# A change to a kernel

A Trainium2 kernel in raw Bass. Each change is traced through the code before it is run; then its result is given, and at the end why.

## The inputs

From the reference program:

~~~python
D_MODEL = 1024
BATCH = 1
SEQ = 1024
DEPTH = 1
D_MIX = D_MODEL
SB_HEAD_DIM = 64
D_SB = D_MIX // 2
SB_HEADS = D_SB // SB_HEAD_DIM
BLOCK_Q = 128
D_LRU = D_MIX // 4
LRU_BLOCKS = 4
LRU_BLOCK = D_LRU // LRU_BLOCKS
LRU_CONV_WIDTH = 4
LRU_C = 8.0
D_CONF = D_MIX // 4
CONF_CONV_WIDTH = 31
D_IN = 3 * D_SB + 2 * D_LRU + 2 * D_CONF
N_GROUPS = 4
EXPERTS_PER_GROUP = 8
N_EXPERTS = N_GROUPS * EXPERTS_PER_GROUP
TOP_K_FINE = 2
D_EXPERT = D_MODEL // 2
MOE_BLOCK = 256
EPS = 1e-6
DEPTH_2 = 2
GRID_W = 64
CTX_LEN = 256
DEEPNORM_ALPHA = (2 * DEPTH_2) ** 0.25
DEEPNORM_BETA = (8 * DEPTH_2) ** -0.25
LN_EPS = 1e-6
N_EVEN = (DEPTH_2 + 1) // 2
N_ODD = DEPTH_2 // 2
GLA_HEADS = 4
GLA_DK = 64
GLA_DV = 128
GLA_QK_W = GLA_HEADS * GLA_DK
GLA_V_W = GLA_HEADS * GLA_DV
GLA_GATE_RANK = 16
GLA_TAU = 16.0
GLA_CHUNK = 64
MLA_HEADS = 8
MLA_NOPE = 64
MLA_ROPE = 32
MLA_V = 64
MLA_Q_RANK = 256
MLA_KV_RANK = 128
MLA_V_W = MLA_HEADS * MLA_V
MLA_SCALE = (MLA_NOPE + MLA_ROPE) ** -0.5
def setup_inputs(seed=0):
    out = dict(first_inputs(seed))
    for name, value in second_inputs(seed + 1).items():
        if name != "x":
            out[name + "_2"] = value
    return out
def setup_inputs(seed=0):
    import zlib
    import numpy as np
    out = dict(_drawn_inputs(seed))
    spreads = {}
    factors = {'k_norm_g': 2.785,
     'lru_ba': 8.0,
     'lru_bx': 6.201,
     'conf_ln_b': 4.255,
     'conf_pw_b': 2.903,
     'ctx_2': 8.0,
     'c_ctx_2': 4.153,
     'ada_b_2': 5.148,
     'gla_b_2': 8.0,
     'gla_norm_g_2': 8.0,
     'mla_q_norm_g_2': 8.0,
     'mla_w_uq_2': 6.905,
     'mla_kv_norm_g_2': 8.0,
     'sgu_b_2': 4.841}
    for name, (base, spread) in spreads.items():
        noise = np.random.default_rng([zlib.crc32(name.encode()), seed]).standard_normal(out[name].shape)
        drawn = base * np.exp(spread * noise) if base else spread * noise
        out[name] = jnp.asarray(drawn.astype(out[name].dtype))
    for name, factor in factors.items():
        out[name] = (out[name] * factor).astype(out[name].dtype)
    return out
~~~

## The kernel

This version passes the check below. Parts that the changes do not touch are left out, as marked.

~~~python
from contextlib import ExitStack
import concourse.bass as bass
from concourse import mybir
F32 = mybir.dt.float32
F32R = mybir.dt.float32r
I32 = mybir.dt.int32
U32 = mybir.dt.uint32
ALU = mybir.AluOpType
ACT = mybir.ActivationFunctionType
AX = mybir.AxisListType.X
ADD, SUB, MUL, MAX, MIN = ALU.add, ALU.subtract, ALU.mult, ALU.max, ALU.min
EPS = 1e-6
# ... lines 13 to 16 left out
    def up(self, *key):
        self.n += self.step
        assert not Signal.settled or self.count[key] == self.n, (self.sem, key)
        self.count[key] = self.n
        return self.sem, self.step
    def at(self, *key):
        return self.sem, self.count[key] if Signal.settled else self.count.get(key, 0)
# ... lines 24 to 26 left out
    def up(self, *key):
        return self.base.up(self.stage, *key)
    def at(self, *key):
        return self.base.at(self.stage, *key)
# ... lines 31 to 42 left out
    def wait_ge(self, sem, value):
        if value > self.had.get(id(sem), 0):
            self.had[id(sem)] = value
            self.e.wait_ge(sem, value)
    def then(self, ins, sig, *key):
        ins.then_inc(*sig.up(*key))
        self.wait_ge(*sig.at(*key))
class Ring:
    def __init__(self, banks):
        self.banks, self.bank, self.before, self.empty = banks, {}, {}, {}
        self.start()
    def start(self):
        self.at, self.held = {}, {}
    def take(self, key, order):
        n = self.at.get(order, 0)
        self.at[order] = n + 1
        return self.take_bank(key, order[n % len(order)])
    def take_bank(self, key, b):
        self.bank[key] = b
        self.before[key] = self.held.get(b)
        self.held[b] = key
        return self.banks[b]
    def ps(self, *key):
        return self.banks[self.bank[key]]
    def emptied(self, *key):
        return self.empty.get(self.before[key], [])
    def frees(self, key, *counts):
        self.empty[key] = list(counts)
# ... lines 71 to 74 left out
NT = 8
D = 1024
CAP = 128
NEXP = 32
NOV = 15
NBLK = NEXP + NOV
# ... lines 81 to 86 left out
    same = (s // 64) == (t // 64)
# ... lines 88 to 117 left out
def build(nc, A, out):
    constants_at = {}
    at = 0
# ... lines 121 to 127 left out
    with ctx:
        MEM = ctx.enter_context(nc.sbuf_tensor("mem", [128, 401 * K4 // 2], F32))
        mem_at = nc.sbuf_base - 401 * K4 * 2
        CS = ctx.enter_context(nc.sbuf_tensor("cst", [128, NC - 256], F32))
        SM = ctx.enter_context(nc.sbuf_tensor("small", [128, 540], F32))
        PSM = ctx.enter_context(nc.psum_tensor("psm", [128, 8, 512], F32))
        PB = Ring([PSM[:, i, :] for i in range(8)])
        banks = PB.banks
        sigs = []
        def sig(name, step=1):
            sigs.append(Signal(ctx.enter_context(nc.semaphore(name)), step))
            return sigs[-1]
        def load(name):
            return sig(name, 16)
        def mem(kb, shape, p=128):
            n = 1
            for s in shape:
                n *= s
            o = round(kb * K4)
            ap = MEM[0:p, o:o + n]
            if len(shape) == 2:
                ap = ap.rearrange("p (a b) -> p a b", a=shape[0])
            if len(shape) == 3:
                ap = ap.rearrange("p (a b c) -> p a b c", a=shape[0], b=shape[1])
            return ap
# ... lines 153 to 158 left out
        def cst(name):
            o, n = constants_at[name]
            return CS[:, o:o + n]
        small_at = [0]
        def small(n):
            o = small_at[0]
            small_at[0] += n
            assert small_at[0] <= 540, small_at
            return SM[:, o:o + n]
        def mm(p, o, l, r, start, stop):
            return p.e.matmul(o, l, r, start=start, stop=stop, skip_group_check=True)
# ... lines 170 to 174 left out
        def take(p, *key, order=ALL):
            ps = PB.take(key, order)
            for count in PB.emptied(*key):
                p.wait_ge(*count)
            return ps
        def take_bank(p, b, *key):
            ps = PB.take_bank(key, b)
            for count in PB.emptied(*key):
                p.wait_ge(*count)
            return ps
# ... lines 185 to 194 left out
        X = mem(0, [NT, D])
        W0, W1, W2 = 64, 80, 96
        TB = 184.5
        xs = A["x"][0].rearrange("(t p) d -> p t d", p=128)
        class Pieces:
# ... lines 200 to 209 left out
            def rows(self, kb, srcs, R, n):
# ... lines 211 to 231 left out
            def frees(self, i, count):
                self.free[i] = count
# ... lines 234 to 243 left out
            def split_vector(self, p, i):
                kb, _, R, n = self.pieces[i]
                w = R // 2 * n
                p.wait_ge(*self.landed(i))
                for q in range(2):
                    h, l = self.halves(kb, w, q)
                    p.wait_ge(*self.hi_done.at(i, q))
                    p.e.tensor_tensor(l, mem(kb + 8, [R * n])[:, w * q:w * q + w], h.bitcast(F32), SUB
                                      ).then_inc(*self.lo_done.up(i, q))
        slot_in = {kb: load(f"slot{kb}_in") for kb in (64, 72, 80, 88, 96, 104, 112, 128, 144, 147, 160)}
        def piece(kb, src, col, n=256):
# ... lines 255 to 267 left out
        rs8 = small(8)
        nb8 = small(8)
        sq8 = small(8)
        def bn_row(p, s, i, src, *key):
            b = bnb[:, 12 * (i % 2):12 * (i % 2) + 12]
            p.e.bn_stats(b[:, 0:6], src[:, 0:512])
            p.then(p.e.bn_stats(b[:, 6:12], src[:, 512:1024]), s, "bn", i, *key)
            p.e.bn_aggr(mvv[:, i, :], b).then_inc(*s.up("mv", i, *key))
        class Turned:
# ... lines 277 to 356 left out
            def split_vector(self, p):
                p.wait_ge(*self.dve.at("norm", self.n // 2 * 2 - 1))
                for q, c, m in self.blocks():
                    s_ = slice(512 * q, 512 * q + 128 * m)
                    src, h, l = PB.ps(self.name, q, c)[:, 0:128 * m], self.dst.hi[c][:, s_], self.dst.lo[c][:, s_]
                    if self.shift is not None and c % 2:
                        self.mod_vector(p, q, c, m)
                    p.wait_ge(*self.act.at("hi", q, c))
                    if self.shift is None:
                        o = p.e.scalar_tensor_tensor(l, src, self.scale[:, c:c + 1], h.bitcast(F32), MUL, SUB)
                    else:
                        o = p.e.tensor_tensor(l, src, h.bitcast(F32), SUB)
                    o.then_inc(*self.dve.up("lo", q, c))
                    PB.frees((self.name, q, c), self.dve.at("lo", q, c))
# ... lines 371 to 374 left out
        rows = mem(150, [256])
        ct = small(94)
        ctv = ct.rearrange("p (j r) -> p j r", j=2)
        XRP = mem(160, [2, 1027])
# ... lines 379 to 418 left out
            p.e.tensor_copy(ct, PB.ps("rows")[:, 0:94]).then_inc(*pro_dve.up("ct"))
            PB.frees(("rows",), pro_dve.at("ct"))
        HT2 = two_rows(32, 0, T)
        n1 = Turned("norm1", NT, lambda i: X[:, i, :], False, HT2, g1, None)
# ... lines 423 to 623 left out
        def lru_scalar(p):
# ... lines 625 to 630 left out
            for j in range(2):
                LT = XRP[:, j, 0:1024]
# ... lines 633 to 655 left out
        def lru_vector(p):
# ... lines 657 to 672 left out
            for j in range(2):
                LT = XRP[:, j, 0:1024]
# ... lines 675 to 680 left out
                    p.e.scalar_tensor_tensor(LT[:, s0], LT[:, s0], 2.0, LTM, MUL, MUL).then_inc(*lru_dve.up("one", j, half))
# ... lines 682 to 788 left out
                    p.e.tensor_tensor(CA[:, j, s0], CA[:, j, s0], CQ[:, j, :], MUL).then_inc(*conf_dve.up("silu", half, j))
# ... lines 790 to 805 left out
        zero = small(1)
        zrow = mem(44, [512])
        ysl = nc.dram_tensor("ysl", [NBLK * 128, D], F32).ap()
        ysl_zero, wo_in = load("ysl_zero"), [load("wo0_in"), load("wo1_in")]
# ... lines 810 to 814 left out
        wo_act, wo_dve, wo_pe = [Later(x, "wo") for x in (at_act, at_dve, at_pe)]
# ... lines 816 to 856 left out
        def keys_tensor(p, s):
            hp, qt = ITEMS[s]
            n = 128 * qt + 128
            for c in range(1 + qt // 4):
# ... lines 861 to 864 left out
                for h in range(2):
                    q0 = 64 * h
# ... lines 867 to 948 left out
        def split_wo_scalar(p, j):
            wo_hi_free(p, j)
            p.wait_ge(*wo_in[j // 4].at(4 * (j // 4) + 3))
            p.e.activation(WH[j], WO[j], ACT.Copy).then_inc(*wo_act.up(j))
        def split_wo_vector(p, j):
            p.wait_ge(*wo_act.at(j))
            p.wait_ge(*wo_in[j // 4].at(4 * (j // 4) + 3))
            p.e.tensor_tensor(WL[j], WO[j], WH[j].bitcast(F32), SUB).then_inc(*wo_dve.up(j))
        def attention_vector(p, conf):
            p.e.memset(zero, 0.0).then_inc(*at_dve.up("zero"))
# ... lines 959 to 962 left out
            p.wait_ge(*at_dve.at("zero"))
# ... lines 964 to 973 left out
        def left_vector(p, s):
# ... lines 975 to 978 left out
            for h in range(2):
                keep = KP[s % 3][:, h, 0:n][:, ::-1]
                p.e.tensor_tensor_scan(keep, keep, zero.broadcast_to([128, n]), 1.0, MUL, ADD).then_inc(*at_dve.up("left", s, h))
        def weighted_vector(p, s):
# ... lines 983 to 985 left out
            if hp == 3:
                p.wait_ge(*ysl_zero.at(NBLK - 1))
# ... lines 988 to 1005 left out
        on_pe, on_act, on_dve = sig("on_pe"), sig("on_act"), sig("on_dve")
        def yt(j):
            return YT[:, j, :] if j < 4 else YB[:, j - 4, :] if j < 6 else YC[:, j - 6, :]
        def out_norm_tensor(p, half):
            for t, (j0, j1) in enumerate(GROUPS):
# ... lines 1011 to 1014 left out
                last.then_inc(*on_pe.up("sum", half, t))
        def out_norm_scalar(p, half):
            s0 = slice(512 * half, 512 * half + 512)
            for t, (j0, j1) in enumerate(GROUPS):
# ... lines 1019 to 1022 left out
                if half:
                    p.wait_ge(*on_pe.at("sum", 0, t))
# ... lines 1025 to 1029 left out
            for t, (j0, j1) in enumerate(GROUPS):
                for j in range(j0, j1):
                    p.wait_ge(*on_dve.at("y", half, j))
                    p.e.activation(YH[j][:, s0], yt(j)[:, s0], ACT.Copy).then_inc(*on_act.up("hi", half, j))
        def out_rsqrt(p, half, t):
            j0, j1 = GROUPS[t]
            p.wait_ge(*on_pe.at("sum", half, t))
            rsqrt(p, NR[3 * half + t], PB.ps("on", half, t), 128 * (j1 - j0), on_act, half, t).then_inc(*on_act.up("r", half, t))
            PB.frees(("on", half, t), on_act.at("ln", half, t))
        def out_norm_vector(p, half):
            s0 = slice(512 * half, 512 * half + 512)
            for t, (j0, j1) in enumerate(GROUPS):
                p.wait_ge(*on_act.at("r", half, t))
                for j in range(j0, j1):
                    y = yt(j)[:, s0]
                    p.e.scalar_tensor_tensor(y, y, ctv[:, j % 2, ONG + j // 2:ONG + j // 2 + 1], NR[3 * half + t], MUL, MUL
                                             ).then_inc(*on_dve.up("y", half, j))
            for t, (j0, j1) in enumerate(GROUPS):
                for j in range(j0, j1):
                    p.wait_ge(*on_act.at("hi", half, j))
                    p.e.tensor_tensor(YL[j][:, s0], yt(j)[:, s0], YH[j][:, s0].bitcast(F32), SUB).then_inc(*on_dve.up("lo", half, j))
        def w_out_tensor(p):
            out_norm_tensor(p, 0)
            p.wait_ge(*wo_dve.at(7))
            for i in range(NT):
                p.wait_ge(*on_dve.at("lo", i // 4, 3))
                for q in range(2):
# ... lines 1057 to 1059 left out
                    last.then_inc(*wo_pe.up(i, q))
# ... lines 1061 to 1067 left out
        def w_out_vector(p):
# ... lines 1069 to 1071 left out
            for i in range(NT):
                p.wait_ge(*x_in[i].at("again"))
                for q in range(2):
                    s_ = slice(512 * q, 512 * q + 512)
                    p.wait_ge(*wo_pe.at(i, q))
                    p.e.tensor_tensor(X[:, i, s_], PB.ps("wo", i, q), X[:, i, s_], ADD).then_inc(*wo_dve.up("x", i, q))
# ... lines 1078 to 1156 stand in the diff
            p.wait_ge(*n2_act.at("rs"))
            p.wait_ge(*g2_in.at())
# ... lines 1159 to 1168 stand in the diff
                    PB.frees(("h2", q, c), n2_dve.at("t", q, c))
        def norm2_scalar(p):
            ada_silu(p)
            p.e.preload_act_table_set(LN_EXP)
            p.wait_ge(*n2_dve.at("zr"))
            p.e.dma_start(h2d[T:T + 1, :], zr).then_inc(*h2_out.up("pad"))
            p.wait_ge(*n2_dve.at("ms"))
            rsqrt(p, rs8, sq8, 1, n2_act, "rs").then_inc(*n2_act.up("rs"))
            for q in range(2):
# ... lines 1178 to 1204 stand in the diff
            for s in shape:
                n *= s
# ... lines 1207 to 1209 left out
        rt_pe, rt_act, rt_dve = sig("rt_pe"), sig("rt_act"), sig("rt_dve")
        L = tmp(8, 36)
        LC, LF = L[:, :, 0:4], L[:, :, 4:36]
        i4 = cst("iota")[:, 0:4].unsqueeze(1).broadcast_to([128, 8, 4])
        i32_ = cst("iota")[:, 0:32].unsqueeze(1).broadcast_to([128, 8, 32])
# ... lines 1215 to 1226 left out
        EI = small(16).bitcast(I32)
        INI = mem(60, [128], p=NBLK).bitcast(I32)
        STI = mem(60.5, [128], p=NBLK).bitcast(I32)
        STF = mem(61, [128], p=NBLK)
        TAB = small(NBLK).bitcast(I32)
        std_init, std_set, std_in = load("std_init"), load("std_set"), load("std_in")
        def onehot(p, o, i, v, n, iota, idx, *key):
            p.then(p.e.tensor_tensor(o, i, bcast(v, n), ALU.is_equal), rt_dve, "eq", *key)
            p.then(p.e.tensor_scalar(o, o, -64.0, 64.0, MUL, ADD), rt_dve, "far", *key)
            p.then(p.e.tensor_tensor(o, o, iota, ADD), rt_dve, "at", *key)
            p.then(p.e.tensor_reduce(idx, o, AX, MIN), rt_dve, "first", *key)
# ... lines 1238 to 1246 stand in the diff
            p.then(e.tensor_reduce(sc, ec, AX, ADD), rt_dve, "sc")
            e.reciprocal(wg_, sc).then_inc(*rt_dve.up("wg"))
            onehot(p, oc, LC, mc, 4, i4, x4, "c")
            p.then(e.tensor_copy(mask.rearrange("p a (g e) -> p a g e", g=4), oc.unsqueeze(3).broadcast_to([128, 8, 4, 8])),
# ... lines 1251 to 1270 left out
            e.tensor_tensor(TOT, PR[:, 7, :], OO[:, 7, :], ADD).then_inc(*rt_dve.up("tot"))
            p.wait_ge(*rt_pe.at("tot"))
            p.then(e.tensor_copy(CN, PB.ps("tot")[:, 0:32]), rt_dve, "cn")
# ... lines 1274 to 1282 left out
            p.wait_ge(*rt_pe.at("pos"))
            p.then(e.tensor_copy(PO, PB.ps("pos")[:, 0:256].rearrange("p (a b) -> p a b", a=8)), rt_dve, "po")
# ... lines 1285 to 1288 left out
            p.then(e.tensor_tensor(PO, PO, cst("eidx").unsqueeze(1).broadcast_to([128, 8, 32]), ADD), rt_dve, "place")
            for k, o in enumerate((o1, o2)):
                p.then(e.tensor_tensor(OV, PO, o, MUL), rt_dve, "of", k)
                p.then(e.tensor_reduce(PS_[:, :, k], OV, AX, ADD), rt_dve, "pos", k)
            e.tensor_copy(POSI, PS_).then_inc(*rt_dve.up("posi"))
            e.tensor_copy(TOKI, cst("tok")).then_inc(*rt_dve.up("toki"))
            io15 = cst("iota")[:, 0:15].unsqueeze(2).broadcast_to([128, 15, 32])
            p.then(e.tensor_tensor(EB, NVI.unsqueeze(1).broadcast_to([128, 15, 32]), io15, ALU.is_le), rt_dve, "eb")
            p.then(e.tensor_reduce(EF[:, 0:15], EB, AX, ADD), rt_dve, "ef")
            p.then(e.tensor_scalar(EF[:, 0:15], EF[:, 0:15], 31.0, None, MIN), rt_dve, "ef31")
            p.then(e.tensor_copy(EF[:, 15:16], NVI[:, 31:32]), rt_dve, "en")
# ... lines 1300 to 1305 stand in the diff
            p.e.tensor_copy(TAB, PB.ps("tab")[:, 0:NBLK]).then_inc(*rt_dve.up("tab"))
            PB.frees(("tab",), rt_dve.at("tab"))
        def router_scalar(p):
            p.wait_ge(*rt_dve.at("ec"))
# ... lines 1310 to 1326 stand in the diff
            p.wait_ge(*rt_dve.at("ini"))
            p.e.dma_start(std[:, :].rearrange("(b s) o -> b (s o)", s=128), INI).then_inc(*std_init.up())
            p.wait_ge(*rt_dve.at("toki"))
            p.wait_ge(*std_init.at())
            for i in range(NT):
# ... lines 1332 to 1349 left out
        WE = Pieces("experts", pieces, slot_in)
# ... lines 1351 to 1358 left out
        rows_in = [load("rows0_in"), load("rows1_in")]
        y_out = [load("y0_out"), load("y1_out")]
        moe_pe, moe_act, moe_dve = sig("moe_pe"), sig("moe_act"), sig("moe_dve")
# ... lines 1362 to 1369 stand in the diff
            k = n % 2
            if n >= 2:
                p.wait_ge(*moe_pe.at("x", n - 2, 1))
            p.e.indirect_dma_start(out=XGB[k], out_offset=None, in_=h2d,
                                   in_offset=bass.IndirectOffsetOnAxis(ap=TAB[:, n:n + 1].bitcast(U32), axis=0)
# ... lines 1375 to 1384 stand in the diff
        def experts_tensor(p):
            turn_tensor(p, 0)
# ... lines 1387 to 1402 left out
        def product_tensor(p, n, v, middle):
            hi, lo = cols(XH[n % 2][0:2], 4), cols(XH[n % 2][2:4], 4)
            for q in range(2):
# ... lines 1406 to 1409 left out
                p.wait_ge(*WE.lo_done.at(i, 1))
# ... lines 1411 to 1423 left out
        def down_tensor(p, n):
# ... lines 1425 to 1427 left out
            for q in range(2):
                i = place["exp_w_down", n, q]
                p.wait_ge(*WE.lo_done.at(i, 1))
                x = Two(cols([h], 4)[2 * q:2 * q + 2], cols([l], 4)[2 * q:2 * q + 2])
                for o in range(2):
                    for j in range(2):
                        last = mm3(p, pss[o][:, :], x, WE.two[i], j, slice(0, 128), slice(512 * o, 512 * o + 512),
                                   q + j == 0, q == 1 and j == 1)
                    last.then_inc(*moe_pe.up("y", n, q, o))
                WE.frees(i, moe_pe.at("y", n, q, 1))
        def ahead_scalar(p, i):
            if i + 3 < len(pieces):
                WE.split_scalar(p, i + 3)
        def ahead_vector(p, i):
            if i + 3 < len(pieces):
                WE.split_vector(p, i + 3)
        def experts_scalar(p):
# ... lines 1445 to 1452 stand in the diff
                product_scalar(p, e, 1, (lambda: turn_scalar(p, e + 1)) if e + 1 < NEXP else None)
                if e + 1 < NEXP:
# ... lines 1455 to 1461 left out
        def turn_scalar(p, n):
            for q in range(2):
# ... lines 1464 to 1466 left out
                p.e.activation(XH[n % 2][q], PB.ps("x", n, q), ACT.Copy).then_inc(*moe_act.up("x", n, q))
        def product_scalar(p, n, v, middle):
# ... lines 1469 to 1472 left out
            if v == 0:
# ... lines 1474 to 1476 left out
                p.e.activation(SGB[n % 2], PB.ps("gu", n, 0), ACT.Silu).then_inc(*moe_act.up("silu", n))
                PB.frees(("gu", n, 0), moe_act.at("silu", n))
        def turn_hidden_scalar(p, n):
# ... lines 1480 to 1482 left out
            p.e.activation(HH[n % 2][0], PB.ps("h", n), ACT.Copy).then_inc(*moe_act.up("h", n))
        def down_scalar(p, n):
# ... lines 1485 to 1487 left out
            for o in range(2):
                p.wait_ge(*moe_pe.at("y", n, 1, o))
                p.e.activation(YBE[k][:, 512 * o:512 * o + 512], PB.ps("y", n, o), ACT.Copy).then_inc(*moe_act.up("y", n, o))
                PB.frees(("y", n, o), moe_act.at("y", n, o))
# ... lines 1492 to 1501 stand in the diff
                product_vector(p, e, 1, (lambda: turn_vector(p, e + 1)) if e + 1 < NEXP else None)
                if e + 1 < NEXP:
# ... lines 1504 to 1516 left out
        def product_vector(p, n, v, middle):
# ... lines 1518 to 1521 left out
            if v == 1:
                p.wait_ge(*moe_pe.at("gu", n, 1, 1))
                p.wait_ge(*moe_act.at("silu", n))
# ... lines 1525 to 1541 left out
        def overflow(p, name, body):
# ... lines 1543 to 1547 left out
            p.wait_ge(*ysl_zero.at(NBLK - 1))
# ... lines 1549 to 1574 left out
        def overflow_tensor(p):
            for b in range(NOV):
# ... lines 1577 to 1584 left out
                for v in range(2):
                    p.wait_ge(*ov_w[v].at(b))
                    p.wait_ge(*ov_dve.at("x", b, 1))
                    if b:
                        p.wait_ge(*(ov_dve.at("hd", b - 1) if v else ov_act.at("silu", b - 1)))
# ... lines 1590 to 1606 left out
        def overflow_scalar(p):
            for b in range(NOV):
# ... lines 1609 to 1612 left out
                p.e.activation(SGB[k], banks[2], ACT.Silu).then_inc(*ov_act.up("silu", b))
# ... lines 1614 to 1616 left out
                p.e.activation(HTB[k], banks[4].rearrange("p (a b) -> p a b", a=4), ACT.Copy).then_inc(*ov_act.up("h", b))
# ... lines 1618 to 1620 left out
                p.e.activation(YBE[k][:, 512:1024], banks[6], ACT.Copy).then_inc(*ov_act.up("y", b))
# ... lines 1622 to 1624 left out
        def overflow_vector(p):
            for b in range(NOV):
# ... lines 1627 to 1634 left out
                p.wait_ge(*ov_act.at("silu", b))
# ... lines 1636 to 1655 left out
        def combine_vector(p):
            for k in range(16):
# ... lines 1658 to 1661 left out
                p.e.scalar_tensor_tensor(X[:, i, :], CB[k % 8], (G1, G2)[q][:, i:i + 1], X[:, i, :], MUL, ADD).then_inc(*cb_dve.up(k))
        def combine_scalar(p):
            for i in range(NT):
                p.wait_ge(*cb_dve.at(2 * i + 1))
                p.e.dma_start(x2d[i], X[:, i, :]).then_inc(*x2_out.up(i))
# ... lines 1667 to 1678 left out
        ctx_in = load("ctx_in")
# ... lines 1680 to 1682 left out
        nL = Turned("lat_norm", NT, lambda i: X[:, i, :], True, HL, SCL["l0"], SH["l0"],
                    at=(122, 126, 130, 134, 138, 163, 167, 171))
        WV = Pieces("even_w", wide(104, 147, w_e, 512) + wide(SA, SB, w_e, 1984) +
# ... lines 1686 to 1699 stand in the diff
        def even_sync(p):
            p.e.dma_start(CXR, A["ctx_2"][0].rearrange("(t p) d -> p t d", p=128)).then_inc(*ctx_in.up())
            first = {0: [nC.all_there()], 3: []}
            for i in range(len(WV.pieces)):
                WV.fetch(p, i, *first.get(i, []))
# ... lines 1705 to 1763 left out
        def by_channels(p, who, name, j, m, ctx_too, beside):
            for src, nrm, t0, o, n in tiles(name, ctx_too):
                ps, dst = PB.ps(name, j, o)[0:m, 0:n], even_dst(name, j, o, n)
# ... lines 1767 to 1817 left out
        def even_elementwise(p, who, split, norms):
# ... lines 1819 to 1832 left out
            for i in range(8):
                if who == "scalar":
                    p.wait_ge(*ev_pe.at("mg", i))
                    p.e.activation(MG[:, i, :], PB.ps("mg", i), ACT.Silu).then_inc(*s.up("mg", i))
# ... lines 1837 to 2025 left out
        def gla_tensor(p):
            run(decays_tensor(p, 0), 100)
            for u, tau, k in UNITS:
# ... lines 2029 to 2044 left out
                order = state_order(k)
# ... lines 2046 to 2115 left out
        def gla_vector(p):
# ... lines 2117 to 2123 left out
            for u, tau, k in UNITS:
                DC = SETS[k][7]
                ahead = decays_vector(p, u + 1) if u < 3 else iter(())
                order = state_order(k)
# ... lines 2128 to 2433 left out
        class Post:
            def __init__(self, name, layer, w_dram, W, at, tmps, tile, arrived, before, parts=None):
# ... lines 2436 to 2439 left out
                self.pe, self.act, self.dve, self.pool = sig(name + "_pe"), sig(name + "_act"), sig(name + "_dve"), sig(name + "_pool")
                self.w_in = [load(name + "_w0_in"), load(name + "_w1_in")]
# ... lines 2442 to 2447 stand in the diff
                p.e.dma_start(self.G, ada_d[l, 0:1, 2048:3072].broadcast_to([128, 1024])).then_inc(*self.rows_in[0].up())
                p.e.dma_start(self.P1, A["post_ln_g_2"][l:l + 1, :].broadcast_to([128, 1024])).then_inc(*self.rows_in[1].up())
                p.e.dma_start(self.P2, A["post_ln_b_2"][l:l + 1, :].broadcast_to([128, 1024])).then_inc(*self.rows_in[2].up())
            def split_scalar(self, p):
                self.before(p)
                y, w = self.parts
                for j in range(8):
                    p.e.activation(y.hi[j], self.tile(j), ACT.Copy).then_inc(*self.act.up("y", j))
                for j in range(8):
                    p.wait_ge(*self.w_in[j // 4].at())
                    p.e.activation(w.hi[j], self.W[:, j, :], ACT.Copy).then_inc(*self.act.up("w", j))
            def split_vector(self, p):
                self.before(p)
                y, w = self.parts
                for j in range(8):
                    p.wait_ge(*self.act.at("y", j))
                    p.e.tensor_tensor(y.lo[j], self.tile(j), y.hi[j].bitcast(F32), SUB).then_inc(*self.dve.up("y", j))
                for j in range(8):
                    p.wait_ge(*self.w_in[j // 4].at())
                    p.wait_ge(*self.act.at("w", j))
                    p.e.tensor_tensor(w.lo[j], self.W[:, j, :], w.hi[j].bitcast(F32), SUB).then_inc(*self.dve.up("w", j))
# ... lines 2469 to 2486 left out
            def scalar(self, p):
                for i in range(NT):
                    p.wait_ge(*self.dve.at("mv", i))
                    rsqrt(p, rs8[:, i:i + 1], mvv[:, i, 1:2], 1, self.act, i).then_inc(*self.act.up("r", i))
# ... lines 2491 to 2494 left out
            def vector(self, p):
                self.before(p)
                p.wait_ge(*self.rows_in[0].at())
                for i in range(NT):
# ... lines 2499 to 2511 left out
                    p.e.scalar_tensor_tensor(nb8[:, i:i + 1], mvv[:, i, 0:1], -1.0, rs8[:, i:i + 1], MUL, MUL).then_inc(*self.dve.up("nb", i))
            def pool_rows(self, p):
                for q in range(1, 3):
                    p.wait_ge(*self.rows_in[q].at())
                for i in range(NT):
                    p.wait_ge(*self.act.at("x", i))
                    p.then(p.e.tensor_tensor(X[:, i, :], X[:, i, :], self.P1, MUL), self.pool, "g", i)
                    p.e.tensor_tensor(X[:, i, :], X[:, i, :], self.P2, ADD).then_inc(*self.pool.up("x", i))
# ... lines 2520 to 2528 left out
        FT, FGT, UT, VT = mem(112, [4, 1024]), mem(128, [4, 1024]), mem(144, [4, 1024]), mem(160, [8, 512])
# ... lines 2530 to 2541 left out
        SGX = [mem(176, [512]), mem(178, [512])]
# ... lines 2543 to 2554 left out
        def odd_sync(p):
# ... lines 2556 to 2559 left out
            p.e.dma_start(SGUB, A["sgu_b_2"].rearrange("a g t -> a (g t)").broadcast_to([128, 512])).then_inc(*sgub_in.up())
# ... lines 2561 to 2565 left out
            for i in range(NT):
                p.e.dma_start(X[:, i, :], x3d[i]).then_inc(*x_in[i].up("x3"))
# ... lines 2568 to 2623 left out
        def odd_scalar(p):
# ... lines 2625 to 2633 left out
            p.e.activation(SGT, PB.ps("sgw").rearrange("p (a b) -> p a b", a=4), ACT.Copy).then_inc(*od_act.up("sgt"))
# ... lines 2635 to 2643 left out
            for n, (name, j0) in enumerate(CHANNELS):
# ... lines 2645 to 2647 left out
                for j, half in JH:
                    if name != "f":
# ... lines 2650 to 2653 left out
                        dst = UT[:, j0 + j, half_of(half)] if name == "u" else FGT[:, j0 + j, half_of(half)] if name == "fg" else SGX[k % 2]
# ... lines 2655 to 2660 left out
            for i in range(4):
                for part in range(2):
                    p.wait_ge(*od_pe.at("ab", i, part))
                    p.e.activation(AB.hi[2 * i + part], PB.ps("ab", i, part), ACT.Copy).then_inc(*od_act.up("ab", i, part))
# ... lines 2665 to 2763 left out
        out_done = load("out_done")
        def out_sync(p):
            for i in range(NT):
                p.wait_ge(*post1.pool.at("x", i))
                p.e.dma_start(od[:, i, :], X[:, i, :]).then_inc(*out_done.up(i))
# ... lines 2769 to 2793 stand in the diff
            post0.sync(p)
            odd_sync(p)
            post1.sync(p)
            out_sync(p)
        def tensor(e):
            p = On(e)
            prologue_tensor(p)
            n1.turn_tensor(p)
            conf = conf_tensor(p)
            project_tensor(p, lru_tensor(p), conf)
# ... lines 2804 to 2816 stand in the diff
            up_tensor(p)
            latent_tensor(p)
# ... lines 2819 to 2843 left out
        def vector(e):
# ... lines 2845 to 2847 left out
            conf = conf_vector(p)
            project_vector(p, lru_vector(p), conf)
# ... lines 2850 to 2863 stand in the diff
            up_vector(p)
            latent_vector(p)
            post0.split_vector(p)
# ... lines 2867 to 2882 left out
        for engine in (tensor, scalar, vector, gpsimd, sync):
# ... lines 2884 to 2910 left out
~~~

## The check

Each version is built for the chip and then run in the instruction-level simulator with its race detector on. The run must end, and the outputs must be finite and agree with the reference within bounds. A version can fail by a data race, a semaphore race, a deadlock, NaN or inf, wrong values, a read of memory that it has not written, or a refusal by the build. The simulator fills memory that was never written with NaN and refuses most reads of bytes that still belong to an earlier tile.

## Change 1, to the kernel above

~~~diff
--- before.py
+++ after.py
@@ -1078,79 +1078,95 @@
                     PB.frees(("wo", i, q), wo_dve.at("x", i, q))
                 if i == 0:
                     out_norm_vector(p, 1)
+                p.wait_ge(*wo_dve.at("x", i, 1))
+                bn_row(p, n2_dve, i, X[:, i, :])
         ada_d = nc.dram_tensor("ada_d", [2, 2, 3072], F32).ap()
-        cnd, SCND = small(16), small(16)
-        sc2 = SCND.rearrange("p (m c) -> p c m", m=2)
-        ARW = [mem(192, [512], p=2), mem(194, [512], p=2)]
-        ABI = [mem(196, [512], p=2), mem(198, [512], p=2)]
-        cond_in, ada_pe, ada_act, ada_dve = load("cond_in"), sig("ada_pe"), sig("ada_act"), sig("ada_dve")
-        ada_b_in = [load("ada_b0_in"), load("ada_b1_in")]
-        ada_out = [load("ada0_out"), load("ada1_out")]
-        ADA_AT = [(W0, W1), (112, 128)]
+        cnd = small(16)
+        SCP = mem(192.5, [8, 32])
+        BIA = mem(62, [512], p=12)
+        ARW = [mem(49 + 2 * g, [512]) for g in range(3)]
+        ADA_AT = [(144, 152), (184.5, 104), (64, 72), (80, 88), (160, 168), (112, 120), (184.5, 176), (64, 72), (80, 88), (160, 168), (112, 120),
+                  (184.5, 176)]
+        cond_in, bias_in, ada_out = load("cond_in"), load("ada_bias_in"), load("ada_out")
+        ada_pe, ada_act, ada_pool_ = sig("ada_pe"), sig("ada_act"), sig("ada_pool")
         def ada_pool(p):
             p.e.dma_start(cnd[:, 0:8], A["c_2"][0].rearrange("(p c) -> p c", c=8)).then_inc(*cond_in.up("c"))
             p.e.dma_start(cnd[:, 8:16], A["c_ctx_2"].rearrange("(p c) -> p c", c=8)).then_inc(*cond_in.up("all"))
+            p.wait_ge(*on_pe.at("sum", 1, 2))
+            p.e.memset(SCP, 0.0).then_inc(*ada_pool_.up("zero"))
         def ada_silu(p):
             p.wait_ge(*cond_in.at("all"))
-            p.e.activation(SCND, cnd, ACT.Silu).then_inc(*ada_act.up())
-        def ada_weights(n):
-            return mem(ADA_AT[n // 6][n % 2], [8, 512])
-        def ada_fetch(p, n):
-            l, ch, k = n // 6, n % 6, n % 2
-            if ch >= 2:
-                p.wait_ge(*ada_pe.at(n - 2))
-            p.e.dma_start(ada_weights(n), A["ada_w_2"][l].rearrange("(p c) n -> p c n", c=8)[:, :, 512 * ch:512 * ch + 512]
-                          ).then_inc(*slot_in[ADA_AT[l][k]].up("ada", n))
-            if n >= 2:
-                p.wait_ge(*ada_dve.at(n - 2))
-            p.e.dma_start(ABI[k], A["ada_b_2"][l:l + 1, 512 * ch:512 * ch + 512].broadcast_to([2, 512])).then_inc(*ada_b_in[k].up(n))
-        def ada_sync(p, n0, n1):
-            for n in range(n0, n1):
-                if n % 6 == 0:
-                    ada_fetch(p, n)
-                    ada_fetch(p, n + 1)
-                p.wait_ge(*ada_dve.at(n))
-                p.e.dma_start(ada_d[n // 6, :, 512 * (n % 6):512 * (n % 6) + 512], ARW[n % 2]).then_inc(*ada_out[n % 2].up(n))
-                if n % 6 < 4:
-                    ada_fetch(p, n + 2)
-        def ada_tensor(p, n0, n1):
-            for n in range(n0, n1):
-                ps = take(p, "ada", n)
-                p.wait_ge(*ada_act.at())
-                p.wait_ge(*slot_in[ADA_AT[n // 6][n % 2]].at("ada", n))
-                for c in range(8):
-                    last = mm(p, ps[0:2, :], sc2[:, c, :], ada_weights(n)[:, c, :], c == 0, c == 7)
-                last.then_inc(*ada_pe.up(n))
-        def ada_vector(p, n0, n1):
-            for n in range(n0, n1):
-                k = n % 2
-                p.wait_ge(*ada_pe.at(n))
-                p.wait_ge(*ada_b_in[k].at(n))
-                if n >= 2:
-                    p.wait_ge(*ada_out[k].at(n - 2))
-                p.e.tensor_tensor(ARW[k], PB.ps("ada", n)[0:2, :], ABI[k], ADD).then_inc(*ada_dve.up(n))
-                PB.frees(("ada", n), ada_dve.at(n))
+            p.wait_ge(*ada_pool_.at("zero"))
+            p.e.activation(SCP[:, :, 0:2], cnd.rearrange("p (m c) -> p c m", m=2), ACT.Silu).then_inc(*ada_act.up("silu"))
+        def ada_slot(i):
+            return slot_in[{184.5: 104}.get(ADA_AT[i][0], ADA_AT[i][0])]
+        def ada_fetch(p, i):
+            g, k = i // 4, i % 4
+            if i >= 5:
+                p.wait_ge(*ada_pe.at(i - 5))
+            if i == 5:
+                p.wait_ge(*n2_pe.at("t", 0, 7))
+                p.wait_ge(*h2_out.at(3))
+            for h in range(2):
+                dst, n0 = mem(ADA_AT[i][h], [2048]), 2048 * g
+                for l, (a, b) in enumerate(((n0, min(n0 + 2048, 3072)), (max(n0, 3072), n0 + 2048))):
+                    if a < b:
+                        p.e.dma_start(dst[:, a - n0:b - n0],
+                                      A["ada_w_2"][l].rearrange("(p c) n -> p c n", c=8)[:, 2 * k + h, a - 3072 * l:b - 3072 * l]
+                                      ).then_inc(*ada_slot(i).up("ada", i, h, l))
+        def ada_landed(i):
+            return ada_slot(i).at("ada", i, 1, 0 if i < 4 else 1)
+        def ada_sync(p):
+            p.wait_ge(*on_dve.at("y", 1, 3))
+            ada_fetch(p, 0)
+            p.wait_ge(*on_pe.at("sum", 1, 2))
+            ada_fetch(p, 1)
+            p.e.dma_start(G2R, A["norm2_g"].broadcast_to([128, 1024])).then_inc(*g2_in.up())
+            norm2_sync(p)
+            for i in range(2, 12):
+                ada_fetch(p, i)
+        def ada_tensor(p, i0, i1):
+            for i in range(i0, i1):
+                g, k = i // 4, i % 4
+                ps = take_bank(p, 5 + g, "ada", g) if k == 0 else PB.ps("ada", g)
+                if k == 0:
+                    p.wait_ge(*ada_act.at("silu"))
+                    p.wait_ge(*bias_in.at())
+                    for j in range(4):
+                        n = 4 * g + j
+                        mm(p, ps[32 * j:32 * j + 32, :], cst("ident")[0:12, n:n + 1].broadcast_to([12, 32]), BIA, True, False)
+                p.wait_ge(*ada_landed(i))
+                for h in range(2):
+                    for j in range(4):
+                        last = mm(p, ps[32 * j:32 * j + 32, :], SCP[:, 2 * k + h, :], mem(ADA_AT[i][h], [2048])[:, 512 * j:512 * j + 512],
+                                  False, k == 3 and h == 1)
+                last.then_inc(*ada_pe.up(i))
+        def ada_rows(p, g):
+            p.wait_ge(*ada_pe.at(4 * g + 3))
+            p.then(p.e.activation(ARW[g], PB.ps("ada", g), ACT.Copy), ada_act, "rows", g)
+            PB.frees(("ada", g), ada_act.at("rows", g))
+            for j in range(4):
+                n = 4 * g + j
+                p.e.dma_start(ada_d[n // 6, :, 512 * (n % 6):512 * (n % 6) + 512], ARW[g][32 * j:32 * j + 2, :]).then_inc(*ada_out.up(n))
         h2d = nc.dram_tensor("h2d", [T + 1, D], F32).ap()
         std = nc.dram_tensor("std", [NBLK * 128, 1], I32).ap()
         H2T = mem(128, [8, T])
         WR = mem(33, [8, 36])
         zr = mem(56, [1024], p=1)
-        G2R = mem(W2, [1024])
-        H2 = [mem(112 + 4 * j, [D]) for j in range(4)]
-        wr_in, g2_in, h2_out = load("wr_in"), load("g2_in"), load("h2_out")
+        G2R = mem(196, [1024])
+        H2 = [mem(kb, [D]) for kb in (112, 116, 120, 124, 96, 100, 104, 108)]
+        LT = mem(60, [512])
+        FEW = (0, 1, 2, 3, 4)
+        wr_in, g2_in, h2_out, h2_rest_out = load("wr_in"), load("g2_in"), load("h2_out"), load("h2_rest_out")
         n2_pe, n2_act, n2_dve = sig("n2_pe"), sig("n2_act"), sig("n2_dve")
         def norm2_sync(p):
             p.wait_ge(*wo_pe.at(7, 1))
             p.e.dma_start(WR[:, :, 0:4], A["router_coarse"][0].rearrange("(p c) g -> p c g", c=8)).then_inc(*wr_in.up("c"))
             p.e.dma_start(WR[:, :, 4:36], A["router_fine"][0].rearrange("(p c) g -> p c g", c=8)).then_inc(*wr_in.up("all"))
-            p.wait_ge(*ysl_zero.at(NBLK - 1))
-            p.e.dma_start(G2R, A["norm2_g"].broadcast_to([128, 1024])).then_inc(*g2_in.up())
+            p.e.dma_start(BIA, A["ada_b_2"].rearrange("l (h n) -> (l h) n", n=512)).then_inc(*bias_in.up())
         def norm2_vector(p):
             p.wait_ge(*wo_pe.at(7, 1))
             p.e.memset(zr, 0.0).then_inc(*n2_dve.up("zr"))
-            for i in range(NT):
-                p.wait_ge(*wo_dve.at("x", i, 1))
-                bn_row(p, n2_dve, i, X[:, i, :])
             p.wait_ge(*n2_dve.at("mv", 7))
             p.then(p.e.tensor_tensor(sq8, mvv[:, :, 0], mvv[:, :, 0], MUL), n2_dve, "sq")
             p.e.tensor_tensor(sq8, sq8, mvv[:, :, 1], ADD).then_inc(*n2_dve.up("ms"))
@@ -1159,10 +1175,9 @@
             for q in range(2):
                 for j in range(4):
                     i = 4 * q + j
-                    if q:
-                        p.wait_ge(*n2_pe.at("t", 0, 7))
-                        p.wait_ge(*h2_out.at(3))
-                    p.e.scalar_tensor_tensor(H2[j], X[:, i, :], rs8[:, i:i + 1], G2R, MUL, MUL).then_inc(*n2_dve.up("h", i))
+                    if i == 6:
+                        p.wait_ge(*ada_pe.at(1))
+                    p.e.scalar_tensor_tensor(H2[i], X[:, i, :], rs8[:, i:i + 1], G2R, MUL, MUL).then_inc(*n2_dve.up("h", i))
                 for c in range(1, 8, 2):
                     p.wait_ge(*n2_pe.at("t", q, c))
                     p.e.tensor_copy(H2T[:, c, 512 * q:512 * q + 512], PB.ps("h2", q, c)).then_inc(*n2_dve.up("t", q, c))
@@ -1178,27 +1193,40 @@
                 for j in range(4):
                     i = 4 * q + j
                     p.wait_ge(*n2_dve.at("h", i))
-                    p.e.dma_start(h2d[128 * i:128 * i + 128, :], H2[j]).then_inc(*h2_out.up(i))
+                    p.e.dma_start(h2d[128 * i:128 * i + 128, :], H2[i]).then_inc(*(h2_rest_out if q else h2_out).up(i))
                 for c in range(0, 8, 2):
                     p.wait_ge(*n2_pe.at("t", q, c))
                     p.e.activation(H2T[:, c, 512 * q:512 * q + 512], PB.ps("h2", q, c), ACT.Copy).then_inc(*n2_act.up("t", q, c))
                     PB.frees(("h2", q, c), n2_act.at("t", q, c))
+            p.wait_ge(*n2_pe.at("logits"))
+            p.e.activation(LT[0:36, :], PB.ps("logits")[0:36, :], ACT.Copy)
+            p.e.activation(LT[64:100, :], PB.ps("logits")[64:100, :], ACT.Copy).then_inc(*n2_act.up("logits"))
+            PB.frees(("logits",), n2_act.at("logits"))
         def norm2_tensor(p):
+            ada_tensor(p, 0, 2)
             for q in range(2):
                 for c in range(8):
-                    ps = take(p, "h2", q, c)
+                    ps = take(p, "h2", q, c, order=FEW)
                     for j in range(4):
                         p.wait_ge(*n2_dve.at("h", 4 * q + j))
-                        last = p.e.transpose(ps[:, 128 * j:128 * j + 128], H2[j][:, c::8], cst("ident"))
+                        last = p.e.transpose(ps[:, 128 * j:128 * j + 128], H2[4 * q + j][:, c::8], cst("ident"))
                     last.then_inc(*n2_pe.up("t", q, c))
-            ps = take(p, "logits")
+                ada_tensor(p, 2 + q, 3 + q)
+            ps = take(p, "logits", order=FEW)
             p.wait_ge(*wr_in.at("all"))
-            p.wait_ge(*n2_act.at("t", 1, 6))
-            p.wait_ge(*n2_dve.at("t", 1, 7))
+            for c in range(8):
+                for q in range(2):
+                    p.wait_ge(*(n2_dve if c % 2 else n2_act).at("t", q, c))
+                    last = mm(p, ps[64 * q:64 * q + 36, :], WR[:, c, :], H2T[:, c, 512 * q:512 * q + 512], c == 0, c == 7)
+            last.then_inc(*n2_pe.up("logits"))
+            ps = take(p, "tokens", order=FEW)
+            p.wait_ge(*n2_act.at("logits"))
             for i in range(NT):
-                for c in range(8):
-                    last = mm(p, ps[:, 36 * i:36 * i + 36], H2T[:, c, 128 * i:128 * i + 128], WR[:, c, :], c == 0, c == 7)
-            last.then_inc(*n2_pe.up("logits"))
+                q0 = 64 * (i // 4)
+                last = p.e.transpose(ps[:, 64 * i:64 * i + 36], LT[q0:q0 + 36, 128 * (i % 4):128 * (i % 4) + 128],
+                                     cst("ident")[q0:q0 + 36, q0:q0 + 36])
+            last.then_inc(*n2_pe.up("tokens"))
+            ada_tensor(p, 4, 12)
         rt_at = [34.5]
         def tmp(*shape):
             n = 1
@@ -1238,9 +1266,9 @@
             p.then(p.e.tensor_tensor(o, iota, bcast(idx, n), ALU.is_equal), rt_dve, "hot", *key)
         def router_vector(p):
             e = p.e
-            p.wait_ge(*n2_pe.at("logits"))
-            p.then(e.tensor_copy(L, PB.ps("logits")[:, 0:288].rearrange("p (a b) -> p a b", a=8)), rt_dve, "logits")
-            PB.frees(("logits",), rt_dve.at("logits"))
+            p.wait_ge(*n2_pe.at("tokens"))
+            p.then(e.tensor_copy(L, PB.ps("tokens").rearrange("p (a b) -> p a b", a=8)[:, :, 0:36]), rt_dve, "logits")
+            PB.frees(("tokens",), rt_dve.at("logits"))
             p.then(e.tensor_reduce(mc, LC, AX, MAX), rt_dve, "mc")
             e.tensor_tensor(ec, LC, bcast(mc, 4), SUB).then_inc(*rt_dve.up("ec"))
             p.wait_ge(*rt_act.at("ec"))
@@ -1300,6 +1328,8 @@
             e.tensor_copy(EI, EF).then_inc(*rt_dve.up("ei"))
             e.memset(INI, T).then_inc(*rt_dve.up("ini"))
         def table_vector(p):
+            for i in range(3):
+                WE.split_vector(p, i)
             p.wait_ge(*std_in.at())
             p.e.tensor_copy(STF, STI).then_inc(*rt_dve.up("stf"))
             p.wait_ge(*rt_pe.at("tab"))
@@ -1310,17 +1340,19 @@
             p.e.activation(ec, ec, ACT.Exp).then_inc(*rt_act.up("ec"))
             p.wait_ge(*rt_dve.at("d2"))
             p.e.activation(e2, e2, ACT.Exp).then_inc(*rt_act.up("e2"))
+            for g in range(3):
+                ada_rows(p, g)
         def router_tensor(p):
-            ps = take(p, "pos")
+            ps = take(p, "pos", order=FEW)
             p.wait_ge(*rt_dve.at("oo"))
             mm(p, ps[:, 0:256], cst("sltu"), OO.rearrange("p a b -> p (a b)"), True, False)
             p.wait_ge(*rt_dve.at("pr", 7))
             mm(p, ps[:, 0:256], cst("ones"), PR.rearrange("p a b -> p (a b)"), False, True).then_inc(*rt_pe.up("pos"))
-            ps = take(p, "tot")
+            ps = take(p, "tot", order=FEW)
             p.wait_ge(*rt_dve.at("tot"))
             mm(p, ps[:, 0:32], cst("ones"), TOT, True, True).then_inc(*rt_pe.up("tot"))
         def table_tensor(p):
-            ps = take(p, "tab")
+            ps = take(p, "tab", order=FEW)
             p.wait_ge(*rt_dve.at("stf"))
             p.e.transpose(ps[:, 0:NBLK], STF, cst("ident")[0:NBLK, 0:NBLK]).then_inc(*rt_pe.up("tab"))
         def router_pool(p):
@@ -1362,8 +1394,8 @@
         def cols(parts, n):
             return [x[:, 128 * c:128 * c + 128] for x in parts for c in range(n)]
         def experts_sync(p):
-            first = {0: [wo_pe.at(7, 1), n2_dve.at("h", 7), ysl_zero.at(NBLK - 1)], 1: [ada_pe.at(4)], 2: [ada_pe.at(5)],
-                     3: [n2_pe.at("logits"), h2_out.at(7)], 4: [n2_pe.at("logits")]}
+            first = {0: [n2_pe.at("t", 1, 7), h2_rest_out.at(7), ysl_zero.at(NBLK - 1)], 1: [ada_pe.at(7)], 2: [ada_pe.at(8)],
+                     3: [ada_pe.at(10)], 4: [n2_pe.at("logits")], 5: [n2_pe.at("logits")], 6: [ada_pe.at(9)]}
             for i in range(len(pieces)):
                 WE.fetch(p, i, *first.get(i, []))
         def gather(p, n):
@@ -1375,10 +1407,12 @@
                                    ).then_inc(*rows_in[k].up(n))
         def experts_pool(p):
             p.wait_ge(*rt_dve.at("tab"))
-            p.wait_ge(*h2_out.at(7))
+            p.wait_ge(*h2_out.at(3))
+            p.wait_ge(*h2_rest_out.at(7))
             p.wait_ge(*rt_act.at("e2"))
             gather(p, 0)
             gather(p, 1)
+            mods_pool(p)
             for e in range(2, NEXP):
                 p.wait_ge(*moe_dve.at("hd", e - 2))
                 gather(p, e)
@@ -1445,8 +1479,7 @@
             for i in range(3):
                 WE.split_scalar(p, i)
             p.wait_ge(*rt_dve.at("tab"))
-            for k in range(2):
-                p.wait_ge(*ada_out[k].at(4 + k))
+            p.wait_ge(*ada_out.at(11))
             turn_scalar(p, 0)
             product_scalar(p, 0, 0, None)
             for e in range(NEXP):
@@ -1492,10 +1525,7 @@
             p.wait_ge(*moe_act.at("y", n, 1))
             p.e.dma_start(ysl[128 * n:128 * n + 128, :], YBE[k]).then_inc(*y_out[k].up(n))
         def experts_vector(p):
-            for i in range(3):
-                WE.split_vector(p, i)
-            for k in range(2):
-                p.wait_ge(*ada_out[k].at(4 + k))
+            p.wait_ge(*ada_out.at(11))
             turn_vector(p, 0)
             product_vector(p, 0, 0, None)
             for e in range(NEXP):
@@ -1686,14 +1716,13 @@
                     [piece(147, w_e, 1568),
                      (SA, [(w_e[:, :, 1824:1984], 0, 160), (w_e[:, :, 1024:1056], 160, 32)], 8, 192),
                      piece(SB, w_e, 0), piece(SA, w_e, 256), piece(SB, w_e, 1056), piece(SA, w_e, 1312)], slot_in)
-        def mods_sync(p):
+        def mods_pool(p):
             for n, (o, v) in enumerate(((gbc, A["gla_b_2"][0].rearrange("k (j p) -> p (k j)", p=128)),
                                         (gnc, A["gla_norm_g_2"][0].rearrange("(p j) -> p j", j=1)),
                                         (qnc, A["mla_q_norm_g_2"][0].rearrange("(j p) -> p j", p=128)),
                                         (kvc, A["mla_kv_norm_g_2"][0].rearrange("(p j) -> p j", j=1)))):
                 p.e.dma_start(o, v, allow_slow_non_contiguous=True).then_inc(*cols_in.up(n))
-            for k in range(2):
-                p.wait_ge(*ada_out[k].at(10 + k))
+            p.wait_ge(*ada_out.at(11))
             for key, l, r in (("l0", 0, 0), ("c0", 0, 1), ("l1", 1, 0)):
                 p.e.dma_start(SH[key], ada_d[l, r, 0:1024].rearrange("(p c) -> p c", c=8)).then_inc(*mods_in.up(key, 0))
                 p.e.dma_start(SCL[key], ada_d[l, r, 1024:2048].rearrange("(p c) -> p c", c=8)).then_inc(*mods_in.up(key, 1))
@@ -2442,6 +2471,7 @@
                 self.rows_in = [load(name + "_gate_in"), load(name + "_ln_g_in"), load(name + "_ln_b_in")]
             def sync(self, p):
                 self.before(p)
+                p.wait_ge(*ada_out.at(11))
                 for q in range(2):
                     p.e.dma_start(self.W[:, 4 * q:4 * q + 4, :], self.wv[:, 4 * q:4 * q + 4, :]).then_inc(*self.w_in[q].up())
                 l = self.layer
@@ -2769,25 +2799,22 @@
             p.wait_ge(*out_done.at(7))
             p.wait_ge(*x2_out.at(7))
             p.wait_ge(*x3_out.at(7))
-            p.wait_ge(*h2_out.at(7))
+            p.wait_ge(*h2_out.at(3))
+            p.wait_ge(*h2_rest_out.at(7))
             p.wait_ge(*ysl_zero.at(NBLK - 1))
             p.wait_ge(*std_init.at())
             p.wait_ge(*std_set.at(7, 1))
+            p.wait_ge(*ada_out.at(11))
             for k in range(2):
                 p.wait_ge(*y_out[k].at(NEXP - 2 + k))
-                p.wait_ge(*ada_out[k].at(10 + k))
         def sync(e):
             p = On(e)
             prologue_sync(p)
             project_sync(p)
             attention_sync(p)
-            norm2_sync(p)
-            ada_sync(p, 0, 4)
-            ada_sync(p, 4, 6)
+            ada_sync(p)
             experts_sync(p)
             overflow(p, "sync", overflow_sync)
-            ada_sync(p, 6, 12)
-            mods_sync(p)
             even_sync(p)
             gla_sync(p)
             up_sync(p)
@@ -2804,13 +2831,10 @@
             attention_tensor(p, conf)
             w_out_tensor(p)
             norm2_tensor(p)
-            ada_tensor(p, 0, 4)
             router_tensor(p)
-            ada_tensor(p, 4, 6)
             table_tensor(p)
             experts_tensor(p)
             overflow(p, "tensor", overflow_tensor)
-            ada_tensor(p, 6, 12)
             even_norms_tensor(p)
             even_tensor(p, latents_tensor(p))
             gla_tensor(p)
@@ -2850,14 +2874,11 @@
             attention_vector(p, conf)
             w_out_vector(p)
             norm2_vector(p)
-            ada_vector(p, 0, 4)
             router_vector(p)
-            ada_vector(p, 4, 6)
             table_vector(p)
             experts_vector(p)
             overflow(p, "vector", overflow_vector)
             combine_vector(p)
-            ada_vector(p, 6, 12)
             even_norms_vector(p)
             even_vector(p, latents_vector(p))
             gla_vector(p)
~~~

### Trace

1. Hunks in order.
- `w_out_vector`: gains `bn_row(p, n2_dve, i, ...)`.
- Ada block: twelve 16 KiB weight pieces at `ADA_AT`, zero-padded `SCP` at 192.5, `BIA` at 62, `ARW` at 49/51/53, PSUM banks 5 to 7, one `ada_out`.
- norm2: eight `H2` tiles (112..128, 96..112), `G2R` at 196, `LT` at 60, ring order `FEW` (banks 0 to 4), logits transposed into "tokens", and `h2_rest_out`.
- Router: reads "tokens"; `ada_rows` enters `router_scalar`.
- `table_vector` takes the three `WE.split_vector` calls.
- `experts_sync` gets new `first` waits; `mods_pool` replaces `mods_sync`; `Post.sync`, the final waits and the engine call lists are adapted.

2. `bn_row` for tile i follows `wo_dve.at("x", i, 1)` on the same engine. `n2_dve` now counts bn 0, mv 0, ... mv 7, zr, sq, ms. All are vector increments in one order. `norm2_vector` still waits for mv 7. Nothing is read early.

3. Do the pieces cover the weight columns? i=0: g=0, k=0, so l=0 gives (0, 2048), and l=1 gives (3072, 2048), which is skipped. i=5: n0=2048 gives (2048, 3072) to columns 0..1023 and (3072, 4096) to 1024..2047 from source 0..1024. i=11: l=0 is (4096, 3072), skipped; l=1 reads 1024..3072. `ada_landed` names l=0 below i=4 and l=1 after, the last increment each time. Correct.

4. Do shared slot semaphores allow a wait to be met by other increments? Slot 64 takes pieces 2 and 7; 80 takes 3 and 8; 160 takes 4 and 9; 112 takes 5 and 10; 104 takes 1, 6 and 11. A refill waits for `ada_pe.at(i - 5)`, which follows landing. Each wait asks for the full count issued so far. Expert pieces on those slots wait for `ada_pe` 7, 8, 10 and 9. No two loads in flight confuse a count.

5. Memory overlaps among printed tiles. Piece 1 uses 104..112, the home of `H2[6]` and `H2[7]`; `if i == 6: p.wait_ge(*ada_pe.at(1))` covers both. Piece 5 uses 112..128 over `H2[0..3]`; it waits for `n2_pe.at("t", 0, 7)` and `h2_out.at(3)`. `h2_out` counts pad plus four, 80, its whole total, so the split into `h2_rest_out` makes that wait exact. Piece 0 at 144..160 lies inside `H2T` (128..160), but `ada_tensor(p, 0, 2)` precedes every transpose, and a copy to `H2T` waits for such a transpose; TensorE matmuls complete in program order. `SCP` ends at 193.5, `G2R` at 200 of 200.5.

6. `LT` (60..62) covers `INI`, `STI` and `STF`. `INI` is set in `router_vector`, which begins by waiting for `n2_pe.at("tokens")`, after the last read of `LT`. `BIA` sits at 62..64 and piece 2 starts at 64. The lru functions assign their own local `LT`, so the new outer name does not leak there.

7. `norm2_sync` loses `ysl_zero.at(NBLK - 1)`. Could router temporaries from 34.5 overwrite `zrow` at 44 while it is still being stored? `weighted_vector` waits on `ysl_zero` at `hp == 3`, earlier on the same vector queue. Closed. Expert piece 0 keeps its own wait.

8. Bias and product matmuls. The bias operand is a [12, 32] broadcast of ident column n; it selects `BIA` row n = 4g+j, matching "(l h) n". Outputs start at partitions 0, 32, 64 and 96 with M=32, legal column tiles. `start=True` clears one quadrant of the bank, so the four groups do not disturb each other, as the Trainium skill's PSUM page has the zero region. The padded `SCP` columns are memset before the Silu through `ada_pool_`. `ARW[g]` copies 128 fully written rows, and DMA takes rows 32j and 32j+1: c and ctx. Values agree.

9. Logits: M=36 at partitions 0 and 64 covers quadrants 0-1 and 2-3 of one bank. The interleaved accumulations are independent. ScalarE copies only written rows, 0..35 and 64..99. The copies are in FIFO order and the second one increments.

10. Tokens: transposes 0 to 3 read `LT` rows 0..35 and 4 to 7 read rows 64..99, all into one bank at columns 64i. Can transposes 3 and 4, from different row tiles, collide? The PSUM page warns that different row tiles of one tiling mode must not write one bank × quadrant at the same time, and nothing but queue order stands between them. This is a real hardware concern. TensorE order fixes the data for the race detector; whether the simulator models this overlap is not shown. It stays open as the chief risk. Shapes fit: 7*64+36 = 484 columns, and the vector reads `[:, :, 0:36]`, exactly the written part.

11. Ring: h2 takes 16 turns over five banks, so logits gets bank 1, tokens 2, pos 3, tot 4, tab 0. Every earlier holder has a `frees`. Ada holds 5, 6 and 7 until `ada_act.at("rows", g)`. The sets never meet.

12. Cycles? PE runs ada 0-1, h2 q=0, ada 2, h2 q=1, ada 3, logits, tokens, ada 4-11, router. Sync issues fetches 2 to 4 freely after `wo_pe.at(7, 1)`; fetch 5 needs only q=0 events; fetch 11 needs `ada_pe` 6. None depends on the router. ACT does e2, then `ada_rows`, and the printed part of `experts_scalar` splits before waiting for tab. The vector's early splits need those hi halves and weights from sync; sync needs no tab. No cycle. `ada_pool` now waits on `on_pe.at("sum", 1, 2)`; the gpsimd call order is left out, so its place cannot be checked.

13. Reuse after ada: the gather waits for `rt_dve.at("tab")`, which follows `rt_pe` tab, behind ada 11 in PE order. ScalarE's and VectorE's turn and product work waits for `ada_out.at(11)`, the full total. `mods_pool` waits the same before reading `ada_d`; its targets `SH` and `SCL` are defined in unseen lines. Tenants of 144, 184.5, 192.5 and 196 during w_out are also unseen, as is the temporaries' upper end below `ARW`.

14. Weighing: no printed line yields a certain fault. The riskiest new access on the simulator is piece 1 under `H2[6]`, closed by `p.wait_ge(*ada_pe.at(1))`. The remaining doubts are step 10's row tiles and the unseen placements. The forecast is a pass, with moderate confidence.

Verdict before the run: it passes the check (chance of passing: 68 in 100).

### Result

The version failed with a data race.

~~~text
PsumBankConflict: PSUM bank conflict (core 0): PE WRITE(psm) and the earlier PE WRITE(psm) both use PSUM bank 2, partitions 0-31, and nothing orders them: the earlier instruction is PE instruction #2208 and engine PE is only synchronized with PE instructions through #2204. PSUM collision: two Tensor Engine matmuls from different row tiles (stationary operands at SBUF partitions 0 and 64, tiling mode 64x128) write the same PSUM bank quadrant (partitions 0-127 and 0-127) without ordering. The PE array runs different row tiles of one tiling mode concurrently; on trn2 this is NRT error 1004 (PSUM_COLLISION) at 4 or more fp32 columns per matmul and silently wrong sums at 1-2 columns.
Prior Instruction I-2705 :  PE Matmult out=[dt.float32@psm_set+1216:[[4096, 128], [1, 36]]] in=[dt.float32@cst_set:[[1320, 36], [1, 36]], dt.float32@mem_set+15744:[[51328, 36], [1, 128]]] start_tensor_calc=True stop_tensor_calc=True is_transpose=True tile_size=(64, 128) tile_position=(0, 0) 
Current Instruction I-2706 :  PE Matmult out=[dt.float32@psm_set+1280:[[4096, 128], [1, 36]]] in=[dt.float32@cst_set+84544:[[1320, 36], [1, 36]], dt.float32@mem_set+3300352:[[51328, 36], [1, 128]]] start_tensor_calc=True stop_tensor_calc=True is_transpose=True tile_size=(64, 128) tile_position=(64, 0) 
~~~

## Trying a fix

Step 10 left this fault open. I-2705 and I-2706, at offsets 1216 and 1280 (bank 2, columns 192 and 256), are transposes 3 and 4, from row tiles 0 and 64. Transpose 4 needs a wait on transpose 3's completion; a second bank would disturb ring and reader.

~~~diff
--- before.py
+++ after.py
@@ -1226,4 +1226,6 @@
                 last = p.e.transpose(ps[:, 64 * i:64 * i + 36], LT[q0:q0 + 36, 128 * (i % 4):128 * (i % 4) + 128],
                                      cst("ident")[q0:q0 + 36, q0:q0 + 36])
+                if i == 3:
+                    p.then(last, n2_pe, "low")
             last.then_inc(*n2_pe.up("tokens"))
             ada_tensor(p, 4, 12)
~~~

The increment sits on transpose 3 itself, and TensorE waits for it before transpose 4; transposes 0 to 2 complete earlier in program order. Every n2_pe count stays in TensorE order, and the later "tokens" count shifts through the same table. The wait depends on no other engine, so no cycle arises. Bank and layout stay as they were. The remaining risk is a second fault after the router, in left-out placements of the experts or temporaries. Chance of passing: 77 in 100.

The patched version passed the check.

The pass confirms that the self-wait between transposes 3 and 4 is enough for the check and that no further fault shows in it; the patched version was not run on a chip. The patch cures the fault. The transposed logits, the single "tokens" bank and the ring order stay.

## Why change 1 failed

The deciding rule comes from the message and from the PSUM page of the Trainium skill: different row tiles of one tiling mode may not write one bank × quadrant at the same time, and software must order them. Queue order does not.

Before the change, the logits matmuls took 128-row operands from `H2T` and `WR`, so there was only one row tile. On a chip (not run) the failing form would be harmed: the page measured error 1004 at four or more fp32 columns, and each transpose writes 36.

The trace in hindsight. Step 10 found the exact pair, transposes 3 and 4, and the rule, then left it open: "whether the simulator models this overlap is not shown". The rule needed no more than the printed lines: one `ps`, two values of `q0`, no wait inside the loop. The check names a data race as a failure, and step 10 itself noted that "nothing but queue order stands between them". Its clause "TensorE order fixes the data for the race detector" was assumed, and the run refuted it. Step 14 then weighed a met condition as a doubt and stated "no printed line yields a certain fault". It was also wrong to name piece 1 under `H2[6]` as the riskiest new access on the simulator; the failing pair was the one that step 10 had named.

Step 11 gave tokens bank 2, which the message confirms. Step 9's logits outputs at partitions 0 and 64 are column tiles with 128-row operands, so they are a different case.

To carry over. When a change puts TensorE instructions of one tiling mode into different row tiles, as operands of at most 64 rows at different start partitions can, check that no two of them write the same PSUM bank and quadrant without a wait for the earlier one's completion between them; queue order is not enough.
